# A change to a kernel

A Trainium2 kernel in raw Bass for eight cores. Each change is traced through the code before it is run; then its result is given, and at the end why.

## The inputs

From the reference program:

~~~python
D_MODEL = 1024
BATCH = 8
SEQ = 2048
DEPTH = 1
DEC_BATCH = 128
DEC_SEQ = 4
PAST_LEN = 16384
PAGE_SIZE = 128
N_META = 16
POOL_WINDOWS = (2, 4, 8, 16)
N_POOL_GROUPS = len(POOL_WINDOWS)
POOL_W = D_MODEL // 2
POOL_GC = POOL_W // N_POOL_GROUPS
POOL_BUF = max(POOL_WINDOWS) - 1
CONV_W = D_MODEL - POOL_W
CONV_HEADS = 4
CONV_K = 3
CONV_BUF = CONV_K - 1
MIX_W = POOL_W + CONV_W
IN_W = POOL_W + 3 * CONV_W
D_FF = 4 * D_MODEL
EPS = 1e-6
kernel_name = "hymba_pool_shortconv_decode_step"
def setup_inputs(seed: int = 0) -> dict:
    key = jax.random.key(seed)
    ks = jax.random.split(key, 16)
    f32 = jnp.float32
    n = lambda k, s, sc: jax.random.normal(k, s, f32) * sc
    return {
        "x_prompt": n(ks[0], (BATCH, SEQ, D_MODEL), 1.0),
        "x_sample": n(ks[1], (DEC_BATCH, DEC_SEQ, D_MODEL), 1.0),
        "state_pool": n(ks[2], (DEPTH, DEC_BATCH, POOL_BUF, POOL_W), 1.0),
        "state_conv": n(ks[3], (DEPTH, DEC_BATCH, CONV_BUF, CONV_W), 1.0),
        "meta_tokens": n(ks[4], (N_META, D_MODEL), 1.0),
        "norm1_g": 1.0 + n(ks[5], (DEPTH, D_MODEL), 0.05),
        "w_in": n(ks[6], (DEPTH, D_MODEL, IN_W), D_MODEL ** -0.5),
        "pool_w": n(ks[7], (DEPTH, N_POOL_GROUPS, POOL_GC, POOL_GC), POOL_GC ** -0.5),
        "pool_scale": 1.0 + n(ks[8], (DEPTH, POOL_W), 0.1),
        "conv_w": n(ks[9], (DEPTH, CONV_K, CONV_W), CONV_K ** -0.5),
        "w_out": n(ks[10], (DEPTH, MIX_W, D_MODEL), MIX_W ** -0.5),
        "norm2_g": 1.0 + n(ks[11], (DEPTH, D_MODEL), 0.05),
        "w1": n(ks[12], (DEPTH, D_MODEL, D_FF), D_MODEL ** -0.5),
        "w2": n(ks[13], (DEPTH, D_FF, D_MODEL), D_FF ** -0.5),
        "final_g": 1.0 + n(ks[14], (D_MODEL,), 0.05),
    }
~~~

## The kernel

This version passes the check below. Parts that the changes do not touch are left out, as marked.

~~~python
import contextlib
import numpy as np
import concourse.bass as bass
import concourse.mybir as mybir
from concourse.bass_utils import run_bass_kernel_spmd
F32 = mybir.dt.float32
BF16 = mybir.dt.bfloat16
U8 = mybir.dt.uint8
ALU = mybir.AluOpType
AF = mybir.ActivationFunctionType
N_CORES = 8
D = 1024
# ... lines 13 to 18 left out
POOL_WIN = (2, 4, 8, 16)
PROMPT_COLS = (448, 464, 464, 448, 224)
NG = len(PROMPT_COLS)
LAST = NG - 1
SKIP = tuple(NMETA if g == 0 else 0 for g in range(NG))
CSKIP = tuple(NMETA - 2 if g == 0 else 0 for g in range(NG))
SCOLS = tuple(NS if g == LAST else 0 for g in range(NG))
M_OUT = tuple(PROMPT_COLS[g] + SCOLS[g] for g in range(NG))
N_IN = tuple(SKIP[g] + M_OUT[g] for g in range(NG))
NB = max(N_IN)
H = 16
UL = H + max(PROMPT_COLS)
NBLK = 4
NSTEP = NBLK * NG
TM = M_OUT[LAST] // 2
# ... lines 34 to 36 left out
class Engine:
    def __init__(self, queue):
        self.queue = queue
        self.passed = {}
    def wait_ge(self, sem, count):
        if count > self.passed.get(id(sem), 0):
            self.queue.wait_ge(sem, count)
            self.passed[id(sem)] = count
def build_nc():
    nc = bass.Bass("TRN2", target_bir_lowering=False)
    def din(name, shape):
        return nc.dram_tensor(name, list(shape), F32, kind="ExternalInput").ap()
    def dout(name, shape):
        return nc.dram_tensor(name, list(shape), F32, kind="ExternalOutput").ap()
    xg = [din("x%d" % g, [4, 128, 2, N_IN[g]] if g < 2 else [128, 8, N_IN[g]]) for g in range(NG)]
# ... lines 52 to 54 left out
    win0_d = din("win0", [4, 128, 2, 4, 128])
# ... lines 56 to 79 left out
    X_OFF, X = [], []
# ... lines 81 to 95 left out
    ONES32 = carve(128 * 4, F32)
# ... lines 97 to 103 left out
    UB = carve(4 * UL * 4, F32, "p (c n) -> p c n", c=4)
# ... lines 105 to 118 left out
    SQ = [carve(2 * NB * 4, F32, "p (t n) -> p t n", t=2) for _ in range(2)]
    ACC = carve(2 * NB * 4, F32, "p (t n) -> p t n", t=2)
# ... lines 121 to 127 left out
    STG = [carve(4096, F32, "p (k n) -> p k n", k=2, at=o) for o in [X_OFF[2] + 4096 * j for j in range(3)] + [X_OFF[3] + 8192]]
    U1 = carve(4 * UL * 4, F32, "p (c n) -> p c n", c=4, at=X_OFF[3])
    assert 4 * NB * 4 <= 8 * N_IN[2] * 2 and 4 * UL * 4 <= 8192 <= 8 * N_IN[3] * 4 - 4096
    RSD = [[carve(NB * 4, F32, at=X_OFF[4] + (2 * g + j) * NB * 4) for j in range(2)] for g in range(2)]
# ... lines 132 to 145 left out
    SQ4 = (SQ[0], SQ[1], ACC, CV0)
    psall = nc.alloc_psum_tensor("psall", [128, 4096], F32).ap()
    PSP = [psall[:, i * 1024:(i + 1) * 1024].rearrange("p (t n) -> p t n", t=2) for i in range(4)]
    def ubuf(g):
        return U1 if g == 1 else UB
# ... lines 151 to 168 left out
    for kind, g, p in ROUND:
# ... lines 170 to 182 left out
    def pair(kind, g, p):
        return PLACE[kind, g, p]
# ... lines 185 to 190 left out
    def norm_src(v, k0, k1):
        return X[v][:, k0:k1, :] if v < 5 else xcols(v % 5, k0, k1)
    def norm_n(v):
        return N_IN[v] if v < 5 else M_OUT[v % 5]
# ... lines 195 to 203 left out
    def tail_pair(p):
        return PSP[(p + 1) % 2]
# ... lines 206 to 208 left out
    with contextlib.ExitStack() as st:
        def sem(name):
            return st.enter_context(nc.semaphore(name))
        cst_in, pwf_in, sp_in, sc_in = sem("cst_in"), sem("pwf_in"), sem("sp_in"), sem("sc_in")
        x_in = [[sem("x%d_%d_in" % (g, j)) for j in range(4)] if g < 2 else sem("x%d_in" % g) for g in range(NG)]
        win0_in = [sem("win0_%d_in" % j) for j in range(4)]
        win_in = [None] + [[sem("win%d_%d_in" % (q, c)) for c in range(4)] for q in range(1, 4)]
        wout_in = [sem("wout%d_in" % j) for j in range(2)]
        w1_in = [[sem("w1_%d_%d_in" % (i, h)) for h in range(2)] for i in range(2)]
        w2_in = [sem("w2_%d_in" % p) for p in range(4)]
        npp_out, nps_out, ncp_out, ncs_out, y_out = sem("npp_out"), sem("nps_out"), sem("ncp_out"), sem("ncs_out"), sem("y_out")
        ones_set, ones32_set, zero_set, psc_set = sem("ones_set"), sem("ones32_set"), sem("zero_set"), sem("psc_set")
        gained_v, gained_a, first_sq, first_sum = sem("gained_v"), sem("gained_a"), sem("first_sq"), sem("first_sum")
        cast_v, cast_a = sem("cast_v"), sem("cast_a")
# ... lines 223 to 228 stand in the diff
        u_halo, scan0_done, scan_done, ws_kept, pool0_done, pool_done, spool = (sem("u_halo"), sem("scan0_done"), sem("scan_done"), sem("ws_kept"),
                                                                                 sem("pool0_done"), sem("pool_done"), sem("spool"))
        tap = [sem("tap%d" % c) for c in range(4)]
        stap = [sem("stap%d" % c) for c in range(4)]
        z_halo = [sem("z_halo%d" % c) for c in range(4)]
        pws_set, wout_folded = sem("pws_set"), sem("wout_folded")
        sq_done, sum_chain, hi_done, ln_done, rs_done, applied = sem("sq_done"), sem("sum_chain"), sem("hi_done"), sem("ln_done"), sem("rs_done"), sem("applied")
        t_added, t_sq, t_sum, t_gain_a, t_gain_p, t_ln, t_rs, t_scaled = (sem("t_added"), sem("t_sq"), sem("t_sum"), sem("t_gain_a"), sem("t_gain_p"),
                                                                          sem("t_ln"), sem("t_rs"), sem("t_scaled"))
# ... lines 238 to 244 stand in the diff
                return z_done, 2 * g + p + 1
            if kind == "b":
                return y_done, 2 * g + p + 1
            if kind == "f":
                return relu_done, relus(g) + p + 1
            return {"o": x_mixed, "d": x_added}[kind], 4 * g + p + 1
        def hidden(i):
            on_v = sum(v <= i for v in SQUARE_V)
            if i // 4 in SEVEN:
                return squared_a, relus(i // 4 + 1) - on_v
            return (squared_v, on_v) if i in SQUARE_V else (squared_a, relus(i // 4) + i % 4 + 1 - on_v)
# ... lines 256 to 261 stand in the diff
            e.wait_ge(cast_v, 4)
            e.wait_ge(cast_a, 4)
            queue.dma_start(out=X[2], in_=xg[2]).then_inc(x_in[2], 16)
            e.wait_ge(pool0_done, 2)
            e.wait_ge(pool_done, 6)
            e.wait_ge(u_halo, 4)
            queue.dma_start(out=X[3], in_=xg[3]).then_inc(x_in[3], 16)
# ... lines 269 to 271 left out
            queue.dma_start(out=X[4], in_=xg[4]).then_inc(x_in[4], 16)
# ... lines 273 to 275 left out
            L = H + PROMPT_COLS[LAST]
            e.wait_ge(u_out_a, 6)
            queue.dma_start(out=npp, in_=UB[:, :, L - 15:L]).then_inc(npp_out, 16)
            e.wait_ge(us_out, 2)
# ... lines 280 to 292 left out
            for j in range(2):
                e.wait_ge(t_scaled, j + 1)
                queue.dma_start(out=yg[LAST][0, j], in_=OUT[0][:, 4 * j:4 * j + 4, :]).then_inc(y_out, 16)
            e.wait_ge(t_scaled, 3)
            queue.dma_start(out=yg[LAST][1, 0], in_=OUT[1][:, 0:4, :]).then_inc(y_out, 16)
# ... lines 298 to 303 left out
        def _(queue):
            e = Engine(queue)
            def claim(kind, g, p):
                for before in BEFORE[kind, g, p]:
# ... lines 308 to 311 left out
                if kind == "d" and g == FOURTH[0] and p == 2:
                    e.wait_ge(applied, 64)
                if kind != "s":
                    return PSP[PLACE[kind, g, p]]
            def warm(n):
                for _ in range(n):
                    queue.matmul(out=PSP[2][:, 1, 0:128], lhsT=ONES, rhs=ONES, start=True, stop=True)
# ... lines 319 to 333 stand in the diff
                    e.wait_ge(cast_a, j + 1)
                for c in range(4):
                    ps = claim("u", g, c // 2) if j == 0 and c % 2 == 0 else PSP[pair("u", g, c // 2)]
                    for k in (2 * j, 2 * j + 1):
                        gained(g, k)
                        ins = queue.matmul(out=ps[:, c % 2, 0:N_IN[g]], lhsT=WIN0K[:, k, c, :], rhs=H2[g][:, k, :], start=(k == 0), stop=(k == 7))
                    if j == 3 and c % 2 == 1:
                        ins.then_inc(u_full, 1)
            def stat(v):
# ... lines 343 to 348 left out
                queue.matmul(out=PSP[3][:, v % 2, 0:n], lhsT=ONES, rhs=HI[:, 0:n], start=True, stop=False)
                queue.matmul(out=PSP[3][:, v % 2, 0:n], lhsT=ONES, rhs=LO[:, 0:n], start=False, stop=True).then_inc(stat_full, 1)
            def fold(q):
                e.wait_ge(pws_set, q + 1)
                e.wait_ge(wout_in[0], 16)
                if q == 0:
                    e.wait_ge(rs_done, 4)
                else:
                    e.wait_ge(wout_folded, q)
# ... lines 358 to 364 stand in the diff
                ps = claim(kind, g, p)
                for t in range(2):
                    c = 2 * p + t
                    if q:
                        e.wait_ge(win_in[q][c], 16)
# ... lines 370 to 375 stand in the diff
                                           start=(k == 0), stop=(k == 7))
                    if t == 0 and fold_at is not None:
                        fold(fold_at)
                ins.then_inc(full, 1)
            def mixed_chunk(g, k):
                if k == 0:
                    e.wait_ge(pool0_done, g + 1)
                    if g == LAST:
                        e.wait_ge(spool, 1)
                elif k < 4:
                    e.wait_ge(pool_done, 3 * g + k)
                    if g == LAST:
# ... lines 388 to 395 left out
            def out_proj(g, p, stat_at=None):
# ... lines 397 to 400 left out
                for part in parts:
                    for t in range(2):
                        d = 2 * p + t
                        for k in part:
                            if stat_at is not None and stat_at[0:2] == (t, k):
                                stat(stat_at[2])
# ... lines 407 to 410 left out
            def up(i, p, stat_at=None):
# ... lines 412 to 456 left out
            def down(i, p, stat_at=None):
# ... lines 458 to 461 left out
                for t in range(2):
                    for f in range(8):
                        if stat_at is not None and stat_at[0:2] == (t, f):
                            stat(stat_at[2])
# ... lines 466 to 469 left out
            def tail_up(half, p):
                lo, h = half * TM, p // 2
                ps = claim("f", NSTEP - 1 + half, p)
                for t in range(2):
                    f = 2 * (p % 2) + t
                    for k in range(8):
                        ins = queue.matmul(out=ps[:, t, 0:TM], lhsT=W1H[1][h][:, k, f * 128:(f + 1) * 128], rhs=H2[LAST][:, k, lo:lo + TM],
# ... lines 477 to 492 left out
            def tail_stat(half):
                out = PSP[2][:, half, 0:TM]
                e.wait_ge(t_sum, (3, 4)[half])
                parts = (0, 2, 3) if half else (0,)
                for p in parts:
                    if p:
                        e.wait_ge(t_sq, 4 * half + p + 1)
                    for t in range(2):
# ... lines 501 to 520 stand in the diff
            in_proj("b", 0, 0, b_full)
            in_proj("c", 1, 1, c_full)
            in_proj("b", 0, 1, b_full)
            in_proj("h", 1, 0, h_full, fold_at=0)
            fold(1)
            in_proj("h", 1, 1, h_full, fold_at=2)
# ... lines 527 to 529 left out
            for p in range(2):
                in_proj("b", 1, p, b_full)
            out_proj(1, 0, stat_at=(0, 1, 2))
            out_proj(1, 1)
            out_proj(1, 2)
            out_proj(1, 3, stat_at=(1, 4, 3))
            in_proj("u", 2, 0, u_full)
            in_proj("u", 2, 1, u_full, stat_at=(1, 4, 4))
            for kind, full in (("c", c_full), ("h", h_full), ("b", b_full)):
                for p in range(2):
                    in_proj(kind, 2, p, full)
            for p in range(2):
                in_proj("u", 3, p, u_full)
            for p in range(2):
                in_proj("c", 3, p, c_full)
            in_proj("h", 3, 0, h_full)
            in_proj("h", 3, 1, h_full, stat_at=(0, 3, 5))
            for p in range(2):
                in_proj("b", 3, p, b_full)
            for p in range(4):
                out_proj(2, p)
            for p in range(2):
                in_proj("u", 4, p, u_full)
            in_proj("c", 4, 0, c_full, stat_at=(0, 5, 6))
            in_proj("c", 4, 1, c_full)
            for p in range(2):
                in_proj("h", 4, p, h_full)
            out_proj(3, 0)
            out_proj(3, 1, stat_at=(1, 6, 7))
# ... lines 559 to 597 left out
        def add_squares(e, queue, v, j):
# ... lines 599 to 603 left out
            queue.tensor_tensor(out=ACC[:, :, 0:n], in0=ACC[:, :, 0:n], in1=SQ[j % 2][:, :, 0:n], op=ALU.add).then_inc(sum_chain, 1)
        def fold_sum(e, queue, v):
            n = norm_n(v)
            e.wait_ge(sum_chain, chain(v) + 3)
            queue.tensor_tensor(out=ACC[:, 0, 0:n], in0=ACC[:, 0, 0:n], in1=ACC[:, 1, 0:n], op=ALU.add).then_inc(sum_chain, 1)
        def low_part(e, queue, v):
            n = norm_n(v)
            e.wait_ge(hi_done, v - 1)
            e.wait_ge(stat_full, v)
            queue.tensor_tensor(out=LO[:, 0:n], in0=ACC[:, 0, 0:n], in1=HI[:, 0:n], op=ALU.subtract).then_inc(sum_chain, 1)
        def conv_rms(e, queue, g, c):
# ... lines 615 to 617 left out
            e.wait_ge(rs_done, 2 * g + 1)
            queue.tensor_tensor(out=cv, in0=cv, in1=RSD[g][0][:, SKIP[g]:SKIP[g] + n], op=ALU.mult).then_inc(tap[c], 1)
        def pool0(e, queue, g):
            u, L = ubuf(g), H + PROMPT_COLS[g]
            u_there(e, g, 0)
            if g >= 2:
                e.wait_ge(o_full, 4 * (g - 2) + 4)
            queue.tensor_tensor(out=MD[g % 2][:, 0, 0:PROMPT_COLS[g]], in0=u[:, 0, H - 1:L - 1], in1=u[:, 0, H:L], op=ALU.subtract).then_inc(pool0_done, 1)
        def u_there(e, g, p):
            e.wait_ge(*(u_out_v, 2 * g + p + 1) if g < 2 else (u_out_a, 2 * (g - 2) + p + 1))
# ... lines 628 to 630 left out
        def spool_add(e, queue, c, level):
            L, Hh, step = 304, 240, 16 << level
            lo = Hh - (POOL_WIN[c] - 2) * 16 + 16 * sum(2 << i for i in range(level))
            src = UBS[:, c, :] if level == 0 else PT[(level - 1) % 2]
            e.wait_ge(us_out, c // 2 + 1)
# ... lines 636 to 639 left out
            queue.tensor_tensor(out=PT[level % 2][:, lo:L], in0=src[:, lo:L], in1=src[:, lo - step:L - step], op=ALU.add).then_inc(spool, 1)
# ... lines 641 to 643 left out
        def free_a2(e, i, p):
# ... lines 645 to 652 left out
            elif i == 1:
# ... lines 654 to 657 left out
        def _(queue):
            e = Engine(queue)
            def gain(g, k):
                e.wait_ge(cst_in, 16)
                e.wait_ge(x_in[g][k // 2], 16)
                queue.tensor_scalar(out=H2[g][:, k:k + 1, :], in0=X[g][:, k:k + 1, :], scalar1=g1T[:, k:k + 1], scalar2=None, op0=ALU.mult).then_inc(gained_v, 1)
            def halves(g, j, sq, after=0):
                n = N_IN[g]
                t = SQ4[j]
                e.wait_ge(first_sq, sq)
                e.wait_ge(first_sum, after)
                queue.tensor_tensor(out=t[:, 0, 0:n], in0=t[:, 0, 0:n], in1=t[:, 1, 0:n], op=ALU.add).then_inc(first_sum, 1)
            def add_square(j, sq, after):
                n = N_IN[1]
# ... lines 672 to 677 stand in the diff
            def scaled_out(g, p, dst, lo, hi, off, power, done):
                kind = "u" if done is u_out_v else "c"
                r = RSD[g][power - 1][:, lo:hi]
# ... lines 681 to 692 stand in the diff
                if g == 0:
                    scaled_out(0, p, ZB[:, 2 * p:2 * p + 2, CSKIP[0]:n], CSKIP[0], n, CSKIP[0], 2, c_out_v)
                else:
                    scaled_out(1, p, CT[:, 2 * p:2 * p + 2, 0:n], 0, n, 0, 2, c_out_v)
            def z_out(g, p):
                c0, lo, n = 2 * p, (0 if g == 0 else H) + CSKIP[g], PROMPT_COLS[g] + SKIP[g] - CSKIP[g]
                ps = PSP[pair("h", g, p)]
                z = ZB[:, c0:c0 + 2, lo:lo + n]
# ... lines 701 to 706 left out
                ins = queue.tensor_tensor(out=z, in0=ps[:, :, 0:n], in1=y, op=ALU.mult)
                if SCOLS[g]:
                    zs = ZBS[:, c0:c0 + 2, 32:96]
                    e.wait_ge(cs_out, p + 1)
                    ins = queue.tensor_tensor(out=zs, in0=ps[:, :, n:n + NS], in1=zs, op=ALU.mult)
                ins.then_inc(z_done, 1)
            def scan0(c):
                w, i = POOL_WIN[c], c - 1
                e.wait_ge(zero_set, 1)
                e.wait_ge(u_out_v, c // 2 + 1)
# ... lines 717 to 719 left out
                queue.tensor_tensor_scan(out=PT[i % 2][:, H - w:H], data0=UB[:, c, H - w:H], data1=ZERO[:, 0:w], initial=0.0,
                                         op0=ALU.add, op1=ALU.subtract).then_inc(scan0_done, 1)
            def scan(g, c):
                w, L, i = POOL_WIN[c], H + PROMPT_COLS[g], 3 * g + c - 1
                u = ubuf(g)[:, c, :]
                s = PT[i % 2]
                u_there(e, g, c // 2)
                if g == 0:
                    e.wait_ge(scan0_done, c)
                    first = s[:, H - 1:H]
                else:
                    e.wait_ge(ws_kept, i - 2)
                    if g < LAST or c == 1:
                        e.wait_ge(ws_kept, i - 1)
                    e.wait_ge(pool_done, i - 1)
                    first = WS[:, c:c + 1]
                if g == LAST and c > 1:
                    e.wait_ge(spool, SPOOL[c])
                queue.tensor_tensor_scan(out=s[:, H:L], data0=u[:, H:L], data1=u[:, H - w:L - w], initial=first, op0=ALU.add, op1=ALU.subtract).then_inc(scan_done, 1)
            def pool(g, c):
# ... lines 740 to 743 left out
                queue.scalar_tensor_tensor(out=MD[g % 2][:, c, 0:L - H], in0=ubuf(g)[:, c, H:L], scalar=-float(w), in1=PT[i % 2][:, H:L],
                                           op0=ALU.mult, op1=ALU.add).then_inc(pool_done, 1)
            def spool0():
                e.wait_ge(us_out, 1)
                e.wait_ge(sp_in, 16)
                e.wait_ge(o_full, 12)
                queue.tensor_tensor(out=MD[0][:, 0, PROMPT_COLS[LAST]:M_OUT[LAST]], in0=UBS[:, 0, 224:288], in1=UBS[:, 0, 240:304], op=ALU.subtract).then_inc(spool, 1)
            def spool_end(c):
                levels = c + 1
                e.wait_ge(spool, SPOOL[c] + levels + 1)
                queue.tensor_tensor(out=MD[0][:, c, PROMPT_COLS[LAST]:M_OUT[LAST]], in0=PT[(levels - 1) % 2][:, 240:304], in1=PT[levels % 2][:, 240:304],
                                    op=ALU.add).then_inc(spool, 1)
            def conv_tap(g, c, j):
# ... lines 757 to 759 left out
                queue.scalar_tensor_tensor(out=cv, in0=ZB[:, c, H - 2 + j:H - 2 + j + n], scalar=cw[:, j, c:c + 1], in1=cv, op0=ALU.mult, op1=ALU.add).then_inc(tap[c], 1)
            def conv_stap(c, j):
# ... lines 762 to 764 left out
                queue.scalar_tensor_tensor(out=cv, in0=ZBS[:, c, 16 * j:16 * j + NS], scalar=cw[:, j, c:c + 1], in1=cv, op0=ALU.mult, op1=ALU.add).then_inc(stap[c], 1)
            def y_out_pair(g, p):
                c0, n = 2 * p, M_OUT[g]
                e.wait_ge(b_full, 2 * g + p + 1)
                for c in (c0, c0 + 1):
                    e.wait_ge(tap[c], taps(g + 1))
                    if g == LAST:
                        e.wait_ge(stap[c], 3)
                if g >= 2:
                    e.wait_ge(o_full, 4 * (g - 2) + 4)
                queue.tensor_tensor(out=MD[g % 2][:, 4 + c0:6 + c0, 0:n], in0=PSP[pair("b", g, p)][:, :, 0:n], in1=cvbuf(g, p)[:, :, 0:n], op=ALU.mult).then_inc(y_done, 1)
            def add_mixed(g, p):
                x = xcols(g, 2 * p, 2 * p + 2)
                e.wait_ge(o_full, 4 * g + p + 1)
                queue.tensor_tensor(out=x, in0=PSP[pair("o", g, p)][:, :, 0:M_OUT[g]], in1=x, op=ALU.add).then_inc(x_mixed, 1)
            def add_mlp(i, p):
# ... lines 781 to 783 left out
                queue.tensor_tensor(out=x, in0=PSP[pair("d", i, p)][:, :, 0:M_OUT[g]], in1=x, op=ALU.add).then_inc(x_added, 1)
            def apply(v, k):
                g, n = v % 5, norm_n(v)
                e.wait_ge(rs_done, 4 + v - 1)
# ... lines 788 to 795 left out
                queue.scalar_tensor_tensor(out=norm_dst(v, k), in0=norm_src(v, k, k + 1), scalar=norm_gain(v)[:, k:k + 1],
                                           in1=PSP[3][:, v % 2, 0:n].unsqueeze(1), op0=ALU.mult, op1=ALU.mult).then_inc(applied, 1)
# ... lines 798 to 810 left out
            def sum_x(i, j):
# ... lines 812 to 816 left out
                e.wait_ge(stat_full, 10)
                e.wait_ge(m_full, 14 * seven(i))
                queue.tensor_tensor(out=XSUM[i >= 15][j][:, :, 0:h], in0=p, in1=q, op=op).then_inc(xs_summed, 1)
            def combine(i, u):
# ... lines 821 to 825 left out
                queue.tensor_tensor(out=c21, in0=G, in1=c21, op=ALU.add).then_inc(combined, 1)
# ... lines 827 to 829 left out
                queue.tensor_tensor(out=c22, in0=B, in1=c11, op=ALU.add).then_inc(combined, 1)
# ... lines 831 to 834 left out
                queue.tensor_tensor(out=c22, in0=G, in1=c22, op=ALU.add).then_inc(combined, 1)
                e.wait_ge(m_full, 7 * n + 7)
                queue.tensor_tensor(out=c11, in0=B, in1=c11, op=ALU.add).then_inc(combined, 1)
# ... lines 838 to 840 left out
            def square(i, p, m, lo, n):
# ... lines 842 to 844 left out
                queue.tensor_tensor(out=A2[m][:, 2 * p:2 * p + 2, lo:lo + n], in0=r, in1=r, op=ALU.mult).then_inc(squared_v, 1)
            def tail_add(half, p):
                i = 4 * half + p
                x = X[LAST][:, 2 * p:2 * p + 2, half * TM:half * TM + TM]
                e.wait_ge(t_full, i + 1)
                queue.tensor_tensor(out=x, in0=tail_pair(p)[:, :, 0:TM], in1=x, op=ALU.add).then_inc(t_added, 1)
            def tail_scale(half, j):
# ... lines 852 to 856 left out
                queue.tensor_tensor(out=y, in0=y, in1=PSP[2][:, half, 0:TM].unsqueeze(1).to_broadcast([128, 4, TM]), op=ALU.mult).then_inc(t_scaled, 1)
            queue.memset(ONES, 1.0 / D).then_inc(ones_set, 1)
            queue.memset(ONES32, 1.0 / D).then_inc(ones32_set, 1)
            queue.memset(ZERO, 0.0).then_inc(zero_set, 1)
            e.wait_ge(cst_in, 16)
            for c in range(4):
                queue.tensor_scalar(out=PSC[:, c:c + 1], in0=psc[:, c:c + 1], scalar1=1.0 / POOL_WIN[c], scalar2=None, op0=ALU.mult).then_inc(psc_set, 1)
            for j in range(4):
                gain(0, 2 * j)
                gain(0, 2 * j + 1)
                halves(0, j, j + 1)
            cast_win0(1)
            cast_win0(2)
# ... lines 870 to 892 stand in the diff
            c_out(0, 1)
            pool(0, 3)
            scan(1, 1)
            z_out(0, 0)
            pool(1, 1)
# ... lines 898 to 904 stand in the diff
            conv_tap(0, 3, 1)
            conv_tap(0, 1, 1)
            conv_tap(0, 2, 2)
            conv_tap(0, 1, 2)
            conv_tap(0, 3, 2)
# ... lines 910 to 917 stand in the diff
            conv_tap(1, 0, 2)
            conv_rms(e, queue, 1, 0)
            z_out(1, 1)
            conv_tap(1, 1, 1)
            conv_tap(1, 2, 1)
# ... lines 923 to 935 left out
            y_out_pair(1, 0)
            low_part(e, queue, 2)
            y_out_pair(1, 1)
# ... lines 939 to 951 left out
            scan(2, 1)
            pool0(e, queue, 2)
            pool(2, 1)
            scan(2, 2)
            scan(2, 3)
# ... lines 957 to 1197 left out
        def _(queue):
            e = Engine(queue)
            def gain(g, k):
                e.wait_ge(cst_in, 16)
                e.wait_ge(x_in[g][k // 2], 16)
                queue.activation(out=H2[g][:, k:k + 1, :], in_=X[g][:, k:k + 1, :], func=AF.Copy, scale=g1T[:, k:k + 1]).then_inc(gained_a, 1)
            def square_piece(g, j):
                e.wait_ge(x_in[g][j], 16)
                if g:
                    e.wait_ge(stat_full, 1)
                queue.activation(out=SQ4[j][:, :, 0:N_IN[g]], in_=X[g][:, 2 * j:2 * j + 2, :], func=AF.Square).then_inc(first_sq, 1)
            def cast_win0(k):
                e.wait_ge(win0_in[k // 2], 16)
                queue.copy(out=WIN0K[:, k].rearrange("p c e -> p (c e)"), in_=STG[k // 2][:, k % 2, :]).then_inc(cast_a, 1)
            def log_rms(v):
                n = norm_n(v)
                e.wait_ge(stat_full, v + 1)
                e.wait_ge(rs_done, 2 * v if v < 2 else v + 2)
                queue.activation(out=RS[:, 0:n], in_=PSP[3][:, v % 2, 0:n], func=AF.Ln, bias=EPS).then_inc(ln_done, 1)
            def rms(v):
                n = norm_n(v)
                e.wait_ge(ln_done, v + 2)
                queue.activation(out=PSP[3][:, v % 2, 0:n], in_=RS[:, 0:n], func=AF.Exp, scale=-0.5).then_inc(rs_done, 1)
            def first_rms(g, power):
                n = N_IN[g]
                e.wait_ge(ln_done, g + 2)
                queue.activation(out=RSD[g][power - 1][:, 0:n], in_=RS[:, 0:n], func=AF.Exp, scale=-0.5 * power).then_inc(rs_done, 1)
            def sq(v, j):
                g, n = v % 5, norm_n(v)
                if v < 5:
                    e.wait_ge(x_in[v], 16)
                elif v < 10:
# ... lines 1230 to 1232 left out
                if v == 2 and j < 3:
                    e.wait_ge(stat_full, 2)
                elif j == 3:
                    e.wait_ge(sum_chain, chain(v) + 1)
                else:
                    e.wait_ge(sum_chain, chain(v - 1) + (5, 3, 2)[j])
                queue.activation(out=(ACC if j == 0 else SQ[j % 2])[:, :, 0:n], in_=norm_src(v, 2 * j, 2 * j + 2), func=AF.Square).then_inc(sq_done, 1)
            def high(v):
                n = norm_n(v)
# ... lines 1242 to 1247 stand in the diff
                if g:
                    r = 0 if g == 1 else g
                    e.wait_ge(pool_done, 3 * r + 2 * p + 1)
                    if p == 0:
                        e.wait_ge(pool0_done, r + 1)
                queue.copy(out=ubuf(g + 1)[:, c0:c0 + 2, 0:H], in_=ubuf(g)[:, c0:c0 + 2, L - H:L]).then_inc(u_halo, 1)
            def keep_ws(g, c):
                L, i = H + PROMPT_COLS[g], 3 * g + c - 1
                e.wait_ge(scan_done, i + 1)
                queue.copy(out=WS[:, c:c + 1], in_=PT[i % 2][:, L - 1:L]).then_inc(ws_kept, 1)
            def tap0(g, c):
                p, n = c // 2, PROMPT_COLS[g]
                e.wait_ge(z_done, 2 * g + p + 1)
                if g == 0:
                    e.wait_ge(stat_full, 2)
                else:
                    e.wait_ge(z_halo[c], g)
                    e.wait_ge(y_done, 7 if g == LAST else 2 * (g - 1) + p + 1)
                queue.activation(out=cvbuf(g, p)[:, c % 2, 0:n], in_=ZB[:, c, H - 2:H - 2 + n], func=AF.Copy, scale=cw[:, 0, c:c + 1]).then_inc(tap[c], 1)
            def stap0(c):
                n = PROMPT_COLS[LAST]
# ... lines 1269 to 1271 left out
            def z_halo_copy(g, c):
                L = H + PROMPT_COLS[g]
                e.wait_ge(tap[c], taps(g) + 3)
                queue.copy(out=ZB[:, c, H - 2:H], in_=ZB[:, c, L - 2:L]).then_inc(z_halo[c], 1)
            def u_out(g, p):
                c0, n = 2 * p, PROMPT_COLS[g]
                ps = PSP[pair("u", g, p)]
                e.wait_ge(u_full, 2 * g + p + 1)
                r = 0 if g == 2 else g - 1
                e.wait_ge(pool_done, 3 * r + 2 * p + 1)
                if p == 0:
                    e.wait_ge(pool0_done, r + 1)
                e.wait_ge(u_halo, 2 * (g - 1) + p + 1)
                queue.copy(out=UB[:, c0:c0 + 2, H:H + n], in_=ps[:, :, 0:n]).then_inc(u_out_a, 1)
                if SCOLS[g]:
                    e.wait_ge(y_done, 8)
                    queue.copy(out=UBS[:, c0:c0 + 2, 240:304], in_=ps[:, :, n:n + NS]).then_inc(us_out, 1)
            def c_out(g, p):
                c0, n = 2 * p, PROMPT_COLS[g]
                ps = PSP[pair("c", g, p)]
                e.wait_ge(c_full, 2 * g + p + 1)
                e.wait_ge(z_halo[c0], g)
                e.wait_ge(z_halo[c0 + 1], g)
                queue.copy(out=ZB[:, c0:c0 + 2, H:H + n], in_=ps[:, :, 0:n]).then_inc(c_out_a, 1)
                if SCOLS[g]:
                    queue.copy(out=ZBS[:, c0:c0 + 2, 32:96], in_=ps[:, :, n:n + NS]).then_inc(cs_out, 1)
# ... lines 1298 to 1301 left out
            def fold_out(q):
                e.wait_ge(fold_full, q + 1)
                queue.copy(out=WOUT[:, q, :].rearrange("p (t n) -> p t n", t=2), in_=PSP[3]).then_inc(wout_folded, 1)
# ... lines 1305 to 1308 left out
            def relu(i, p, n):
# ... lines 1310 to 1314 left out
                queue.activation(out=RB[p % 2][:, :, 0:n], in_=PSP[pair("f", i, p)][:, :, 0:n], func=AF.Relu).then_inc(relu_done, 1)
            def square(i, p, m, lo, n):
                e.wait_ge(relu_done, relus(i) + p + 1)
                free_a2(e, i, p)
                queue.activation(out=A2[m][:, 2 * p:2 * p + 2, lo:lo + n], in_=RB[p % 2][:, :, 0:n], func=AF.Square).then_inc(squared_a, 1)
# ... lines 1320 to 1323 left out
            def take(i, u, j):
# ... lines 1325 to 1331 left out
                queue.copy(out=RT[(0, 2 + u)[j]][:, 0:m], in_=psall[:, 512 * (3 * u + 1 - j):512 * (3 * u + 1 - j) + m]).then_inc(m_out, 1)
# ... lines 1333 to 1364 left out
            def tail_square(half, p):
# ... lines 1366 to 1373 left out
                queue.activation(out=tail_squares(half, p), in_=X[LAST][:, 2 * p:2 * p + 2, half * TM:half * TM + TM], func=AF.Square).then_inc(t_sq, 1)
            def tail_gain(half, k):
                e.wait_ge(t_added, 4 * half + k // 2 + 1)
                queue.activation(out=OUT[half][:, k:k + 1, :], in_=X[LAST][:, k:k + 1, half * TM:half * TM + TM], func=AF.Copy, scale=fgT[:, k:k + 1]).then_inc(t_gain_a, 1)
            def tail_log(half):
                e.wait_ge(stat_full, 15 + half)
                e.wait_ge(*(t_rs, 1) if half else (rs_done, 16))
                queue.activation(out=RS[:, 0:TM], in_=PSP[2][:, half, 0:TM], func=AF.Ln, bias=EPS).then_inc(t_ln, 1)
            def tail_rms(half):
                e.wait_ge(t_ln, half + 1)
                queue.activation(out=PSP[2][:, half, 0:TM], in_=RS[:, 0:TM], func=AF.Exp, scale=-0.5).then_inc(t_rs, 1)
            queue.dma_start(out=CST, in_=cst_d).then_inc(cst_in, 16)
            e.wait_ge(ones32_set, 1)
            queue.activation(out=RS[:, 0:8], in_=ONES32[:, 0:8], func=AF.Ln, bias=EPS).then_inc(ln_done, 1)
            for j in range(4):
                square_piece(0, j)
# ... lines 1390 to 1400 stand in the diff
            gain(1, 3)
# ... lines 1402 to 1409 stand in the diff
            log_rms(1)
            first_rms(1, 1)
            first_rms(1, 2)
            keep_ws(0, 2)
            u_halo_copy(1, 0)
            keep_ws(0, 3)
            u_halo_copy(1, 1)
            keep_ws(1, 1)
            tap0(0, 0)
            for q in range(4):
                scale_pool_w(q)
            keep_ws(1, 2)
            tap0(0, 2)
            tap0(0, 3)
            keep_ws(1, 3)
            z_halo_copy(0, 0)
            tap0(0, 1)
            z_halo_copy(0, 2)
            z_halo_copy(0, 1)
            z_halo_copy(0, 3)
            fold_out(0)
            fold_out(1)
            tap0(1, 0)
            fold_out(2)
            z_halo_copy(1, 0)
            fold_out(3)
            tap0(1, 1)
            tap0(1, 2)
# ... lines 1438 to 1460 left out
            u_out(2, 0)
# ... lines 1462 to 1464 left out
            u_out(2, 1)
            keep_ws(2, 1)
            u_halo_copy(2, 0)
            c_out(2, 0)
            keep_ws(2, 2)
            keep_ws(2, 3)
# ... lines 1471 to 1608 left out
            tail_square(1, 3)
            tail_log(1)
            tail_rms(1)
            e.wait_ge(t_scaled, 4)
            queue.dma_start(out=yg[LAST][1, 1], in_=OUT[1][:, 4:8, :]).then_inc(y_out, 16)
# ... lines 1614 to 1625 stand in the diff
            for j in range(2):
                queue.dma_start(out=WOUT[:, 4 * j:4 * j + 4, :], in_=wout_d[j]).then_inc(wout_in[j], 16)
            def load_w1(b, h):
                if b == 0:
                    e.wait_ge(*((u_full, 10), (c_full, 10))[h])
                elif b == 1:
# ... lines 1632 to 1635 left out
            def load_w2(b):
                for p in range(4):
                    if b == 0:
                        e.wait_ge(o_full, 20)
                    else:
                        e.wait_ge(d_full, 4 * (NG * (b - 1) + LAST) + p + 1)
                    queue.dma_start(out=W2B[:, p], in_=w2_d[b, p]).then_inc(w2_in[p], 16)
            def tail_sum(half, p):
                e.wait_ge(t_sq, 4 * half + p + 1)
                e.wait_ge(t_sum, 3 * half + p - 1)
                total = tail_squares(half, 0)
                queue.tensor_tensor(out=total, in0=total, in1=tail_squares(half, p), op=ALU.add).then_inc(t_sum, 1)
# ... lines 1648 to 1653 stand in the diff
            conv_rms(e, queue, 0, 3)
            conv_rms(e, queue, 1, 3)
            fold_sum(e, queue, 2)
            add_squares(e, queue, 3, 3)
            fold_sum(e, queue, 3)
# ... lines 1659 to 1748 left out
~~~

## The check

Each version is built for the chip and then run in the instruction-level simulator with its race detector on. The run must end, and the outputs must be finite and agree with the reference within bounds. A version can fail by a data race, a semaphore race, a deadlock, NaN or inf, wrong values, a read of memory that it has not written, or a refusal by the build. The simulator fills memory that was never written with NaN and refuses most reads of bytes that still belong to an earlier tile. The race detector takes semaphore waits and drains, with what follows from them, as order. Queue order serves between TensorE's matmuls and transposes, except in the row-tile case below; on another engine it does not order a compute instruction's write after an earlier compute instruction's read, whatever the distance. It also counts as data races, when nothing orders them, two engines on one PSUM bank and 32-partition quadrant, reads included; two matmuls from different row tiles of one tiling mode into one bank and quadrant; and two Pool instructions in which different Q7 cores both read or both write the same 16 partitions, the cores being counted from each operand's start partition. A wait on an engine's compute instruction covers its earlier compute instructions. Most reads of SBUF or PSUM bytes last written under another tensor's name are refused, padding included.

## Change 1, to the kernel above

~~~diff
--- before.py
+++ after.py
@@ -223,6 +223,7 @@
         u_full, c_full, h_full, b_full, o_full = sem("u_full"), sem("c_full"), sem("h_full"), sem("b_full"), sem("o_full")
         f_full, d_full, t_full, stat_full, fold_full = sem("f_full"), sem("d_full"), sem("t_full"), sem("stat_full"), sem("fold_full")
         u_out_v, u_out_a, us_out, c_out_v, c_out_a, cs_out = sem("u_out_v"), sem("u_out_a"), sem("us_out"), sem("c_out_v"), sem("c_out_a"), sem("cs_out")
+        u_taken = sem("u_taken")
         z_done, y_done, x_mixed, relu_done, x_added = sem("z_done"), sem("y_done"), sem("x_mixed"), sem("relu_done"), sem("x_added")
         squared_v, squared_a = sem("squared_v"), sem("squared_a")
         w_summed, xs_summed, m_full, m_out, combined = sem("w_summed"), sem("xs_summed"), sem("m_full"), sem("m_out"), sem("combined")
@@ -238,7 +239,7 @@
         block = st.enter_context(nc.Block())
         def emptied(kind, g, p):
             if kind == "u":
-                return (u_out_v, 2 * g + p + 1) if g < 2 else (u_out_a, 2 * (g - 2) + p + 1) if g < LAST else (us_out, p + 1)
+                return (u_out_v, p + 1) if g == 0 else (u_taken, p + 1) if g == 1 else (u_out_a, 2 * (g - 2) + p + 1) if g < LAST else (us_out, p + 1)
             if kind == "c":
                 return (c_out_v, 2 * g + p + 1) if g < 2 else (c_out_a, 2 * (g - 2) + p + 1) if g < LAST else (cs_out, p + 1)
             if kind == "h":
@@ -256,6 +257,12 @@
         @block.sync
         def _(queue):
             e = Engine(queue)
+            for j in range(4):
+                queue.dma_start(out=X[0][:, 2 * j:2 * j + 2, :], in_=xg[0][j]).then_inc(x_in[0][j], 16)
+            for j in range(4):
+                queue.dma_start(out=STG[j], in_=win0_d[j].rearrange("p k c e -> p k (c e)")).then_inc(win0_in[j], 16)
+            for j in range(4):
+                queue.dma_start(out=X[1][:, 2 * j:2 * j + 2, :], in_=xg[1][j]).then_inc(x_in[1][j], 16)
             e.wait_ge(win_in[1][0], 16)
             queue.dma_start(out=PWF, in_=pwt_d).then_inc(pwf_in, 16)
             e.wait_ge(wout_in[1], 16)
@@ -319,15 +326,18 @@
             def gained(g, k):
                 if g == 0:
                     e.wait_ge(gained_v, k + 1)
-                elif k in (1, 4, 6):
-                    e.wait_ge(gained_v, 9 + (1, 4, 6).index(k))
+                elif k in (1, 4, 6, 7):
+                    e.wait_ge(gained_v, 9 + (1, 4, 6, 7).index(k))
                 else:
-                    e.wait_ge(gained_a, 1 + (0, 2, 3, 5, 7).index(k))
+                    e.wait_ge(gained_a, 1 + (0, 2, 3, 5).index(k))
             def first_stat(j):
                 e.wait_ge(first_sum, j + 1)
                 ins = queue.matmul(out=PSP[3][:, 0, 0:N_IN[0]], lhsT=ONES32, rhs=SQ4[j][:, 0, 0:N_IN[0]], start=(j == 0), stop=(j == 3))
                 if j == 3:
                     ins.then_inc(stat_full, 1)
+            def second_stat():
+                e.wait_ge(first_sum, 9)
+                queue.matmul(out=PSP[3][:, 1, 0:N_IN[1]], lhsT=ONES32, rhs=SQ4[0][:, 0, 0:N_IN[1]], start=True, stop=True).then_inc(stat_full, 1)
             def u_step(g, j):
                 if g == 0:
                     e.wait_ge(cast_v, j + 1)
@@ -358,7 +368,7 @@
                 for t in range(2):
                     ins = queue.matmul(out=PSP[3][:, t, :], lhsT=PWS[:, q, :], rhs=WOUT[:, q, t * 512:(t + 1) * 512], start=True, stop=True)
                 ins.then_inc(fold_full, 1)
-            def in_proj(kind, g, p, full, fold_at=None, stat_at=None):
+            def in_proj(kind, g, p, full, fold_at=None, stat_at=None, sum_at=None):
                 q = "uchb".index(kind)
                 skip = {"u": 0, "c": CSKIP[g], "h": CSKIP[g], "b": SKIP[g]}[kind]
                 n = N_IN[g] - skip
@@ -370,6 +380,8 @@
                     for k in range(8):
                         if stat_at is not None and stat_at[0:2] == (t, k):
                             stat(stat_at[2])
+                        if sum_at == (t, k):
+                            second_stat()
                         if g >= 2:
                             e.wait_ge(applied, 8 * (g - 2) + k + 1)
                         ins = queue.matmul(out=ps[:, t, 0:n], lhsT=WIN0K[:, k, c, :] if q == 0 else WIN[q][:, c, k, :], rhs=H2[g][:, k, skip:],
@@ -501,20 +513,18 @@
                         ins = queue.matmul(out=out, lhsT=ONES32, rhs=tail_squares(half, p)[:, t, :], start=(p + t == 0), stop=(p == parts[-1] and t == 1))
                 ins.then_inc(stat_full, 1)
             e.wait_ge(ones_set, 1)
-            warm(60)
+            warm(90)
             e.wait_ge(ones32_set, 1)
             for j in range(4):
                 first_stat(j)
-                warm(8)
+                if j < 3:
+                    warm(8)
             for j in range(4):
                 u_step(0, j)
             for j in range(4):
                 u_step(1, j)
-            e.wait_ge(first_sum, 8)
-            queue.matmul(out=PSP[3][:, 1, 0:N_IN[1]], lhsT=ONES32, rhs=SQ4[0][:, 0, 0:N_IN[1]], start=True, stop=False)
-            queue.matmul(out=PSP[3][:, 1, 0:N_IN[1]], lhsT=ONES32, rhs=SQ4[3][:, 0, 0:N_IN[1]], start=False, stop=True).then_inc(stat_full, 1)
-            for p in range(2):
-                in_proj("c", 0, p, c_full)
+            in_proj("c", 0, 0, c_full)
+            in_proj("c", 0, 1, c_full, sum_at=(0, 4))
             for p in range(2):
                 in_proj("h", 0, p, h_full)
             in_proj("c", 1, 0, c_full)
@@ -672,6 +682,11 @@
                 e.wait_ge(first_sq, sq)
                 e.wait_ge(first_sum, after)
                 queue.tensor_tensor(out=SQ4[0][:, :, 0:n], in0=SQ4[0][:, :, 0:n], in1=SQ4[j][:, :, 0:n], op=ALU.add).then_inc(first_sum, 1)
+            def add_half(t, after):
+                n = N_IN[1]
+                e.wait_ge(first_sq, 8)
+                e.wait_ge(first_sum, after)
+                queue.tensor_tensor(out=SQ4[0][:, 0, 0:n], in0=SQ4[0][:, 0, 0:n], in1=SQ4[3][:, t, 0:n], op=ALU.add).then_inc(first_sum, 1)
             def cast_win0(k):
                 e.wait_ge(win0_in[k // 2], 16)
                 queue.tensor_copy(out=WIN0K[:, k].rearrange("p c e -> p (c e)"), in_=STG[k // 2][:, k % 2, :]).then_inc(cast_v, 1)
@@ -681,12 +696,16 @@
                 e.wait_ge(rs_done, 2 * g + power)
                 queue.tensor_tensor(out=dst, in0=PSP[pair(kind, g, p)][:, :, lo - off:hi - off], in1=r.unsqueeze(1).to_broadcast([128, 2, hi - lo]),
                                     op=ALU.mult).then_inc(done, 1)
-            def u_out(g, p):
-                lo, n = (0 if g == 0 else H), N_IN[g]
-                e.wait_ge(u_full, 2 * g + p + 1)
-                if g == 1:
-                    e.wait_ge(cast_a, 4)
-                scaled_out(g, p, ubuf(g)[:, 2 * p:2 * p + 2, lo:lo + n], 0, n, 0, 1, u_out_v)
+            def u_out(p):
+                n = N_IN[0]
+                e.wait_ge(u_full, p + 1)
+                scaled_out(0, p, UB[:, 2 * p:2 * p + 2, 0:n], 0, n, 0, 1, u_out_v)
+            def scale_u(p):
+                n = N_IN[1]
+                u = U1[:, 2 * p:2 * p + 2, H:H + n]
+                e.wait_ge(u_taken, p + 1)
+                e.wait_ge(rs_done, 3)
+                queue.tensor_tensor(out=u, in0=u, in1=RSD[1][0][:, 0:n].unsqueeze(1).to_broadcast([128, 2, n]), op=ALU.mult).then_inc(u_out_v, 1)
             def c_out(g, p):
                 n = N_IN[g]
                 e.wait_ge(c_full, 2 * g + p + 1)
@@ -870,23 +889,24 @@
             cast_win0(5)
             cast_win0(7)
             gain(1, 1)
-            u_out(0, 0)
-            u_out(0, 1)
+            u_out(0)
+            u_out(1)
             gain(1, 4)
             scan0(1)
             scan0(2)
+            gain(1, 6)
+            gain(1, 7)
             add_square(1, 6, 4)
-            gain(1, 6)
             add_square(2, 7, 5)
-            halves(1, 3, 8, 6)
-            halves(1, 0, 7, 7)
+            halves(1, 0, 7, 6)
+            add_half(0, 7)
+            add_half(1, 8)
             scan(0, 1)
-            pool0(e, queue, 0)
+            c_out(0, 0)
             pool(0, 1)
             scan(0, 2)
-            u_out(1, 0)
-            u_out(1, 1)
-            c_out(0, 0)
+            scale_u(0)
+            scale_u(1)
             scan0(3)
             pool(0, 2)
             scan(0, 3)
@@ -898,7 +918,6 @@
             scan(1, 2)
             z_out(0, 1)
             conv_tap(0, 0, 1)
-            scan(1, 3)
             conv_tap(0, 0, 2)
             c_out(1, 0)
             conv_tap(0, 2, 1)
@@ -910,8 +929,9 @@
             conv_rms(e, queue, 0, 1)
             c_out(1, 1)
             y_out_pair(0, 0)
+            y_out_pair(0, 1)
             pool(1, 2)
-            y_out_pair(0, 1)
+            scan(1, 3)
             pool(1, 3)
             z_out(1, 0)
             conv_tap(1, 0, 1)
@@ -1242,6 +1262,9 @@
                 e.wait_ge(sum_chain, chain(v) + 4)
                 e.wait_ge(stat_full, v)
                 queue.copy(out=HI[:, 0:n], in_=ACC[:, 0, 0:n]).then_inc(hi_done, 1)
+            def take_u(p):
+                e.wait_ge(u_full, 2 + p + 1)
+                queue.copy(out=U1[:, 2 * p:2 * p + 2, H:H + N_IN[1]], in_=PSP[pair("u", 1, p)][:, :, 0:N_IN[1]]).then_inc(u_taken, 1)
             def u_halo_copy(g, p):
                 c0, L = 2 * p, H + PROMPT_COLS[g]
                 e.wait_ge(*(u_out_v, 2 * g + p + 1) if g < 2 else (u_out_a, 2 * (g - 2) + p + 1))
@@ -1390,11 +1413,11 @@
             cast_win0(0)
             e.wait_ge(ln_done, 1)
             log_rms(0)
+            cast_win0(3)
             first_rms(0, 1)
-            cast_win0(3)
-            first_rms(0, 2)
             cast_win0(4)
             cast_win0(6)
+            first_rms(0, 2)
             gain(1, 0)
             square_piece(1, 0)
             gain(1, 2)
@@ -1402,8 +1425,9 @@
             square_piece(1, 1)
             gain(1, 5)
             square_piece(1, 2)
-            gain(1, 7)
             square_piece(1, 3)
+            take_u(0)
+            take_u(1)
             u_halo_copy(0, 0)
             u_halo_copy(0, 1)
             keep_ws(0, 1)
@@ -1614,12 +1638,7 @@
         @block.gpsimd
         def _(queue):
             e = Engine(queue)
-            for j in range(4):
-                queue.dma_start(out=X[0][:, 2 * j:2 * j + 2, :], in_=xg[0][j]).then_inc(x_in[0][j], 16)
-            for j in range(4):
-                queue.dma_start(out=STG[j], in_=win0_d[j].rearrange("p k c e -> p k (c e)")).then_inc(win0_in[j], 16)
-            for j in range(4):
-                queue.dma_start(out=X[1][:, 2 * j:2 * j + 2, :], in_=xg[1][j]).then_inc(x_in[1][j], 16)
+            e.wait_ge(x_in[1][0], 16)
             for q in range(1, 4):
                 for c in range(4):
                     queue.dma_start(out=WIN[q][:, c:c + 1], in_=win_d[q - 1, c:c + 1].rearrange("c p k e -> p c k e")).then_inc(win_in[q][c], 16)
@@ -1648,6 +1667,7 @@
             def tail_gain(k):
                 e.wait_ge(t_added, 4 + k // 2 + 1)
                 queue.tensor_scalar(out=OUT[1][:, k:k + 1, :], in0=X[LAST][:, k:k + 1, TM:2 * TM], scalar1=fgT[:, k:k + 1], scalar2=None, op0=ALU.mult).then_inc(t_gain_p, 1)
+            pool0(e, queue, 0)
             pool0(e, queue, 1)
             conv_rms(e, queue, 0, 0)
             conv_rms(e, queue, 0, 2)
~~~

### Trace

**Step 1. Hunks in order.**
- Semaphore `u_taken` is added, and `emptied("u",1,p)` now returns `(u_taken, p+1)`.
- The loads of X[0], STG and X[1] move from the gpsimd queue to sync. Gpsimd gains `e.wait_ge(x_in[1][0], 16)`.
- `gained` for g=1 takes 7 from `gained_v` (indices 1, 4, 6, 7), and `gained_a` covers 0, 2, 3, 5.
- `second_stat` is one matmul into PSP[3][:,1], waiting for `first_sum` 9, placed inside `in_proj("c",0,1)` at (0,4).
- Warm counts change (90; none after the last first_stat).
- Vector: `add_half`, `u_out(p)` for g=0 only, and `scale_u(p)` in place on U1. The order changes: gain 6 comes earlier, gain 7 is new here, `c_out(0,0)` comes earlier, `pool0(0)` is dropped, and `scan(1,3)` moves from after `conv_tap(0,0,1)` to after `pool(1,2)`. `y_out_pair(0,1)` moves ahead of `pool(1,2)`.
- Scalar: `take_u` copies PSUM to U1, `first_rms(0,2)` comes later, and `gain(1,7)` is dropped.
- Gpsimd: `pool0(e, queue, 0)` is added before `pool0(e, queue, 1)`.

**Step 2. Do the gain counts line up?** Vector issues eight gains for g=0, then `gain(1,1)`, `(1,4)`, `(1,6)`, `(1,7)`, giving 9, 10, 11, 12. The tensor engine waits for 9 + index in (1,4,6,7), the same numbers. Scalar keeps 0, 2, 3, 5 at 1 to 4, matching `(0, 2, 3, 5)`.

**Step 3. The first_sum chain.** `halves(0,j,j+1)` gives 1..4. `add_square(1,6,4)` gives 5 and `add_square(2,7,5)` gives 6. `halves(1,0,7,6)` gives 7, `add_half(0,7)` gives 8 and `add_half(1,8)` gives 9. From `add_square(1,6,4)` on, each waits for the previous count, so the read-modify-writes of SQ4[0] are ordered. `second_stat` waits for 9. SQ4[3] is CV0, and `tap0(0,c)` rewrites conv buffers only after `stat_full` 2, which follows `second_stat` and therefore both `add_half` reads. That reuse is covered.

**Step 4. rs_done and RS.** Scalar runs `first_rms(0,1)` (1), casts 4 and 6, then `first_rms(0,2)` (2). `log_rms(1)` waits for `rs_done` 2 before rewriting RS. `c_out(0,0)` needs 2, and `scale_u` needs 3 from `first_rms(1,1)`. Numbers agree.

**Step 5. U1 by two engines.** `take_u(p)` waits for `u_full` 3 or 4, and only `u_step(1,3)` raises those. `scale_u(p)` waits for `u_taken` p+1 and then multiplies in place, incrementing `u_out_v` to 3 and 4. Readers of U1 for g=1 pass `u_there`, that is `u_out_v` ≥ 2+p+1, so none sees the unscaled copy. `u_halo_copy(0,p)` writes columns 0:H, disjoint from H onward. The lost `cast_a` 4 wait follows from `u_full`, since `u_step(0,3)` waits for `cast_a` 4. U1 takes 7680 bytes at X_OFF[3], below STG[3] at 8192. Closed.

**Step 6. pool0(0) on gpsimd.** It reads UB (SBUF) and writes MD[0] (SBUF); GpSimd's ban concerns PSUM only. It waits for `u_out_v` 1. UB's column group 0 is overwritten later by `u_halo_copy(1,0)` and `u_out(2,0)`, both of which wait for `pool0_done` 1. The two gpsimd increments are on one queue. `pool0(2)` on vector needs `u_out_a` 1, behind `in_proj("u",2,0)`, which the tensor engine issues after `out_proj(1, …)` has waited for `pool0_done` 2. No ambiguous count there.

**Step 7. Moved loads.** Sync issues the twelve loads before its `win_in` wait. Gpsimd waits for `x_in[1][0]` 16, which sync provides without any gpsimd dependency. No circle.

**Step 8. Does the move of scan(1,3) disturb scalar's queue?** `scan_done` is raised by scan(0,1..3) to 3, scan(1,1) to 4, scan(1,2) to 5, scan(1,3) to 6. Scalar's `keep_ws(1,3)` computes i = 3·1+3−1 = 5 and waits for `scan_done` 6. The scalar list, which the diff leaves alone here, runs:

`keep_ws(1, 2)`, `tap0(0, 2)`, `tap0(0, 3)`, `keep_ws(1, 3)`, `z_halo_copy(0, 0)`, `tap0(0, 1)`.

So `tap0(0,1)` cannot be issued until scan(1,3) has finished.

The new vector list after `z_out(0,1)` runs: `conv_tap(0,0,1)`, `conv_tap(0,0,2)`, `c_out(1,0)`, `conv_tap(0,2,1)`, `conv_tap(0,3,1)`, `conv_tap(0,1,1)`, `conv_tap(0,2,2)`, `conv_tap(0,1,2)`, `conv_tap(0,3,2)`, …, `conv_rms(0,1)`, `c_out(1,1)`, `y_out_pair(0,0)`, `y_out_pair(0,1)`, `pool(1,2)`, `scan(1,3)`.

`conv_tap(0,1,1)` accumulates onto channel group 1 of the conv buffer, whose first write is `tap0(0,1)`. So vector needs scalar's `tap0(0,1)` ahead of `scan(1,3)`, while scalar needs `scan(1,3)` ahead of `tap0(0,1)`.

**Step 9. Is the vector side of that loop really a wait?** The opening lines of `conv_tap` are left out. A printed wait settles it without them: `y_out_pair(0,0)` runs `e.wait_ge(tap[c], taps(g + 1))` for c = 0 and 1. `taps` itself is not printed. `z_halo_copy(g,c)` waits for `taps(g) + 3`, which at g=0 is the tap0 plus two conv taps, and `conv_rms` adds the fourth, so `taps(1)` reads as 4. For c=1 those four are `tap0(0,1)`, `conv_tap(0,1,1)`, `conv_tap(0,1,2)` and `conv_rms(0,1)`. Without `tap0(0,1)` at most 3 can arrive, and the g=1 taps on that semaphore are later. Thus even if `conv_tap` did not wait, vector stops at `y_out_pair(0,0)` at the latest, still ahead of `scan(1,3)`.

**Step 10. Can anything else free scalar?** `scan_done` is incremented only inside `scan`, on vector. The next such instructions, `scan(2, …)`, are later still on the same queue. The Trainium skill's PSUM page calls the ScalarE and VectorE queues strict FIFO, so neither engine can reach past its blocked wait. In the old order `scan(1,3)` stood right after `conv_tap(0,0,1)` and needed only `ws_kept` 4 and `pool_done` 4, from `keep_ws(1,1)` and `pool(1,1)`, both ahead of the loop.

**Step 11. Earlier stops?** Up to there, the scalar chain `take_u`, `keep_ws(0,1)`, `log_rms(1)` needs scan(0,1) and `second_stat`, which precede `scale_u`. Pair placements (PLACE, BEFORE) are left out, but the new `emptied` entry is met by `take_u`, which needs only `u_full`. No earlier stop or race shows.

**Step 12. Weighing.** The new U1 path, the sums and the moved pool0 hold. The moved `scan(1,3)` forms a cycle on every schedule: vector waits for `tap[1]`, and scalar waits at `keep_ws(1,3)` for `scan_done` 6. The forecast is a deadlock.

Verdict before the run: it deadlocks (chance of passing: 3 in 100).

### Result

The version deadlocked.

~~~text
DeadlockException: Deadlock detected!
simulate(): machine quiescent with 5 timeline(s) still parked — deadlock:
  Core 0: ACT waits for DVE, DVE waits for ACT.
  Core 0: ACT is stuck at I-6931 (EventSemaphore, just before kernel.py:1280): scan_done (Sem187) is 5 and must be >= 6. DVE I-5477 (TensorScalarPtr, kernel.py:757) would add 1, but comes 24 instructions after I-5453, where DVE is stuck; 9 more instructions would add to it.
  Core 0: DVE is stuck at I-5453 (EventSemaphore, just before kernel.py:779): tap1 (Sem193) is 0 and must be >= 1. ACT I-6935 (Activation, kernel.py:1289) would add 1, but comes 4 instructions after I-6931, where ACT is stuck; 16 more instructions would add to it.
  Core 0: PL is stuck at I-8190 (EventSemaphore, just before kernel.py:629): tap2 (Sem194) is 2 and must be >= 3. ACT I-6961 (Activation, kernel.py:1289) would add 1, but comes 30 instructions after I-6931, where ACT is stuck; 14 more instructions would add to it.
  Core 0: PE is stuck at I-493 (EventSemaphore, just before kernel.py:387): y_done (Sem174) is 0 and must be >= 1. DVE I-5468 (TensorTensor, kernel.py:794) would add 1, but comes 15 instructions after I-5453, where DVE is stuck; 9 more instructions would add to it.
  Core 0: SP is stuck at I-65 (EventSemaphore, just before kernel.py:275): pool_done (Sem190) is 4 and must be >= 6. DVE I-5474 (TensorScalarPtr, kernel.py:763) would add 1, but comes 21 instructions after I-5453, where DVE is stuck; 10 more instructions would add to it.
~~~

## Trying a fix

Step 8 found this: ACT's `scan_done` 5 of 6 is `keep_ws(1, 3)`, and DVE's `tap1` 0 of 1 is `conv_tap(0, 1, 1)`. Moving the keep behind `tap0(0, 1)` and the g=0 halo copies breaks the circle and leaves `scan(1, 3)` in its new place.

~~~diff
--- before.py
+++ after.py
@@ -1446,5 +1446,4 @@
             tap0(0, 2)
             tap0(0, 3)
-            keep_ws(1, 3)
             z_halo_copy(0, 0)
             tap0(0, 1)
@@ -1452,4 +1451,5 @@
             z_halo_copy(0, 1)
             z_halo_copy(0, 3)
+            keep_ws(1, 3)
             fold_out(0)
             fold_out(1)
~~~

`tap0(0, 1)` and the halo copies need only vector work ahead of `scan(1, 3)`, and `tap0(1, 0)`, which needs `z_out(1, 0)`, stays behind the keep. The keep remains the sixth `ws_kept`, which `scan(2, 2)` awaits before rewriting `PT[1]`. The folds now wait for `scan(1, 3)`; the left-out pair placements could hide a second circle, or the deadlock a later race, but a pass is likely. Chance of passing: 87 in 100.

The patched version passed the check.

The run confirms that the two queues finish in the new order; the patched version was not run on a chip. The patch cures the circle with no added wait. `fold_out(0)` stands behind `keep_ws(1, 3)`, and so behind `scan(1, 3)`, both before and after the patch. "need only vector work" is false: `tap0(0, 1)` also needs TensorE's `stat_full` 2, which `log_rms(1)` has already awaited on ACT, and each halo copy needs ACT's own `tap0` of its channel group. "The folds now wait" is false in two ways: `fold(0)` does not wait for `scan(1, 3)`, and for the later folds the wait is not new. `scan(1, 3)` ahead of `conv_tap(0, 1, 1)` would break this circle too (not run).

## Why change 1 failed

The rule comes from the code together with the message: a queue does not issue past its unmet wait, so no schedule is left once each awaited increment lies behind the other engine's stop.

Before the change, `scan(1, 3)` stood right after `conv_tap(0, 0, 1)`, which protected ACT's order.

A chip would hang too (not run): the PSUM page calls both queues strict FIFO, and the hang guide lists unsatisfiable semaphore waits as a cause.

The trace in hindsight. Step 8 decided it, setting the moved `scan(1,3)` against ACT's unchanged list, and it holds. In step 10, the "only" passes over `u_out_v` 4 and `u_halo` 2, which `u_there` asks for and which `scan(1,2)`, earlier on DVE's own queue, has already awaited, so nothing changes. In step 5, not every reader of U1 passes `u_there`: `u_halo_copy(1, p)` waits for the same `u_out_v` count directly, and `scale_u` itself reads the unscaled copy; its result there stands.

Step 9 inferred `taps(1)` = 4 because `taps` and the opening of `conv_tap` are left out. The message makes that inference unneeded, without confirming the value 4: DVE stopped earlier, just before kernel.py:779, the `scalar_tensor_tensor` line of `conv_tap` (line 760 plus the 19 lines added above it), and never reached `y_out_pair(0,0)`. Step 11 left PLACE and BEFORE open. The result shows no earlier stop, and the patched version met no second one.

To carry over. When an instruction that raises a semaphore is moved later on one engine's queue, list what now stands ahead of it, and check whether the consumer's queue must pass its wait on that semaphore before it can supply any of those.
